# A change to a kernel

A Trainium2 kernel in Tile. Each change is traced through the code before it is run; then its result is given, and at the end why.

## The inputs

From the reference program:

~~~python
D_MODEL = 1024
BATCH = 1
SEQ = 256
DEPTH = 2
CTX_LEN = 256
GRID_W = 64
EPS = 1e-6
N_MOD = 6
A_HEADS = 8
A_DIM = 64
A_QBLOCK = 128
ROPE_THETA = 10000.0
B_HEADS = 8
B_DIM = 128
B_CHUNK = 64
SHORT_CONV = 5
C_WIDTH = 1024
C_BLOCKS = 16
LRU_C = 8.0
N_BRANCH = 3
P_HEADS = 8
P_KEYS = 128
P_EXPERTS = P_KEYS * P_KEYS
P_QDIM = 256
P_TOPK = 16
P_BLOCK = 128
A_QKV = 3 * A_HEADS * 2 * A_DIM
B_QKV = 3 * B_HEADS * B_DIM
IN_SPLITS = (A_QKV, B_QKV, B_HEADS * B_DIM, 2 * B_HEADS, 2 * B_HEADS, C_WIDTH, C_WIDTH, N_BRANCH * D_MODEL)
IN_WIDTH = A_QKV + B_QKV + B_HEADS * B_DIM + 4 * B_HEADS + 2 * C_WIDTH + N_BRANCH * D_MODEL
kernel_name = "hybrid_diffattn_gdn_rglru_peer_prefix_dit"
~~~

The reference program's inputs, by name, type and shape:

~~~text
x: float32 [1, 256, 1024]
c: float32 [1, 1024]
ctx: float32 [1, 256, 1024]
c_ctx: float32 [1024]
w_ada: float32 [2, 1024, 6144]
b_ada: float32 [2, 6144]
norm1_g: float32 [2, 1024]
norm2_g: float32 [2, 1024]
w_in: float32 [2, 1024, 12320]
attn_qn_g: float32 [2, 64]
attn_kn_g: float32 [2, 64]
lam_q1: float32 [2, 64]
lam_k1: float32 [2, 64]
lam_q2: float32 [2, 64]
lam_k2: float32 [2, 64]
attn_sub_g: float32 [2, 128]
gdn_conv_w: float32 [2, 5, 3072]
gdn_a_log: float32 [2, 2, 8]
gdn_dt_bias: float32 [2, 2, 8]
gdn_norm_g: float32 [2, 128]
lru_conv_w: float32 [2, 5, 1024]
lru_conv_b: float32 [2, 1024]
lru_w_r: float32 [2, 2, 16, 64, 64]
lru_b_r: float32 [2, 2, 1024]
lru_w_i: float32 [2, 2, 16, 64, 64]
lru_b_i: float32 [2, 2, 1024]
lru_lambda: float32 [2, 2, 1024]
w_branch: float32 [2, 3, 1024, 1024]
w_out: float32 [2, 1024, 1024]
peer_wq: float32 [2, 1024, 2048]
peer_subkeys: float32 [2, 8, 2, 128, 128]
peer_u: float32 [2, 16384, 1024]
peer_v: float32 [2, 16384, 1024]
~~~

## The kernel

This version passes the check below. Parts that the changes do not touch are left out, as marked.

~~~python
import itertools
import math
from contextlib import ExitStack
import numpy as np
import concourse.bass as bass
from concourse import mybir
F32 = mybir.dt.float32
F32R = mybir.dt.float32r
BF16 = mybir.dt.bfloat16
I32 = mybir.dt.int32
U32 = mybir.dt.uint32
AF = mybir.ActivationFunctionType
ALU = mybir.AluOpType
AX = mybir.AxisListType
PSUM = bass.MemoryType.PSUM
P = 128
NTOK = 512
NC = 256
DEPTH = 2
EPS = 1e-6
CST = {}
_o = 0
# ... lines 23 to 26 left out
CSTW = _o
B_AQ, B_AK, B_AV, B_BQ, B_BK, B_BV, B_Z, B_CX, B_CG, B_MG = 0, 8, 16, 24, 32, 40, 48, 56, 64, 72
class Net:
    def __init__(self, tc, ctx, I, out, dbg=None, stop=None):
        self.tc, self.nc, self.ctx, self.I, self.out = tc, tc.nc, ctx, I, out
        self.dbg, self.stop = dbg or {}, stop
        nc = self.nc
        self.V, self.S, self.T = nc.vector, nc.scalar, nc.tensor
# ... lines 35 to 37 left out
        pool = lambda name, **kw: ctx.enter_context(tc.tile_pool(name=name, reuse_waits="tile", **kw))
        self.cp = pool("cst", bufs=1)
        self.sp = pool("small", bufs=1)
        self.wp = pool("wts", bufs=1)
        self.hp = pool("hid", bufs=1)
        self.par = pool("par", bufs=1)
        self.pp = pool("ps", bufs=1, space=PSUM)
        self.consts()
    def nm(self, s):
        self.uid += 1
        return f"{s}_{self.uid}"
    def t(self, pool, shape, dt=F32, tag=None, bufs=1):
        return pool.tile(shape, dt, name=self.nm(tag), tag=tag, bufs=bufs)
    def mm(self):
        self.nmm += 1
        if self.th and self.nmm % 3 == 0:
            return self.t(self.pp, [P, 512], F32, "acx", 1)
        return self.t(self.pp, [P, 512], F32, "mm", 2)
    def acc(self):
        if self.th == "x":
            return self.px()
        self.nacc += 1
        return self.t(self.pp, [P, 512], F32, "ac" + (self.th or "gx"[self.nacc % 2]), 1)
    def px(self):
        return self.t(self.pp, [P, 512], F32, "p" + (self.th or "x"), 2)
    def pg(self):
        return self.t(self.pp, [P, 512], F32, "pg", 2)
    th, nacc, nmm, l = None, 0, 0, 0
    def dbgout(self, name, ap):
        if name in self.dbg:
            self.nc.sync.dma_start(self.dbg[name], ap)
    def split(self, h, l, src, pool=False):
        self.S.copy(h, src)
        if pool:
            return self.nc.gpsimd.tensor_tensor(l, src, h.bitcast(F32), ALU.subtract)
        return self.V.tensor_tensor(l, src, h.bitcast(F32), ALU.subtract)
    def mm3(self, out, lh, ll, rh, rl, first, last):
        mm = self.T.matmul
        mm(out, lh, rh, start=first, stop=False)
        mm(out, lh, rl, start=False, stop=False)
        mm(out, ll, rh, start=False, stop=last)
    def rsqrt(self, pool, x, tag, n=3):
        V = self.V
        shp = list(x.shape)
        y = self.t(pool, shp, F32, tag + "y", 2)
        s = self.t(pool, shp, F32, tag + "s", 2)
        V.tensor_scalar(y.bitcast(I32), x.bitcast(I32), 1, None, ALU.arith_shift_right)
        V.tensor_scalar(y.bitcast(I32), y.bitcast(I32), -1.0, float(0x5F3759DF), ALU.mult, ALU.add)
        for _ in range(n):
            V.tensor_tensor(s, y, y, ALU.mult)
            V.scalar_tensor_tensor(s, s, -0.5, x, ALU.mult, ALU.mult)
            V.scalar_tensor_tensor(y, s, 1.5, y, ALU.add, ALU.mult)
        return y
    def wblock(self, dram):
        raw = self.t(self.wp, [P, 1024], F32, "wraw", 3)
        self.nc.sync.dma_start(raw, dram)
        self.wturn += 1
        nx = (1, 3)[self.l] if self.wextra else 0
        pool, tag, n = (self.wextra, "x", nx) if self.wturn % (2 + nx) >= 2 else (self.wp, "", 2)
        wh = self.t(pool, [P, 1024], F32R, "wh" + tag, n)
        wl = self.t(pool, [P, 1024], F32R, "wl" + tag, n)
        self.wsum += self.wshare
        onp = self.wsum >= 1.0
        self.wsum -= 1.0 if onp else 0.0
        self.split(wh, wl, raw, onp)
        return wh, wl
    def tblock(self, ps, dram, t0, hl=None, t1=None):
        hh, hlo = hl or (self.hh, self.hl)
        wh, wl = self.wblock(dram)
        for k in range(8):
            s = slice(k * P, (k + 1) * P)
            self.mm3(ps, wh[:, s], wl[:, s], hh[:, k, t0:t1], hlo[:, k, t0:t1], k == 0, k == 7)
    def consts(self):
        nc, V, cp = self.nc, self.V, self.cp
        c = cp.tile([P, CSTW], F32, name="cst")
# ... lines 113 to 115 left out
        self.identR = cp.tile([P, P], F32R, name="identR")
        V.tensor_copy(self.identR, self.C["ident"])
        self.selR = cp.tile([P, 32], F32R, name="selR")
        V.tensor_copy(self.selR, c[:, CST["sel1"][0]:CST["selh"][1]])
        ones = cp.tile([P, P], F32, name="ones")
        V.memset(ones, 1.0)
        self.ones = ones
        self.iota16 = cp.tile([P, 16], BF16, name="iota16")
        V.tensor_copy(self.iota16, self.C["iota16"])
        self.mods = cp.tile([P, 2, 48, 2], F32, name="mods")
    def ada_setup(self):
        nc, V, S = self.nc, self.V, self.S
        self.cs = self.cp.tile([P, 8, 32], F32, name="csil")
        V.memset(self.cs, 0.0)
        cd = self.cp.tile([P, 8, 2], F32, name="cond")
        nc.sync.dma_start(cd, self.I["cond"])
        self.bada = self.cp.tile([P, 2, 48], F32, name="bada")
        nc.sync.dma_start(self.bada, self.I["bada"].rearrange("l p m -> p l m"))
        th = self.cp.tile([P, 8, 2], F32, name="csth")
        S.activation(th, cd, AF.Tanh, scale=0.5)
        V.tensor_scalar(th, th, 0.5, 0.5, ALU.mult, ALU.add)
        V.tensor_tensor(self.cs[:, :, :2], cd, th, ALU.mult)
        self.fold = self.cp.tile([P, 2], F32, name="fold")
        V.tensor_reduce(self.fold, self.C["ident"].rearrange("p (j c) -> p c j", c=32)[:, :2], AX.X, ALU.add)
    def ada(self, l, b):
        T = self.T
        ps = self.mm()
        for k in range(4):
            w = self.t(self.wp, [P, 2, 512], F32, "wraw", 3)
            self.nc.sync.dma_start(w, self.I["wada"][l, b, k])
            for i in range(2):
                j = 2 * k + i
                q = j % 4 * 32
                T.matmul(ps[q:q + 32], self.cs[:, j], w[:, i], start=j < 4, stop=j >= 4)
        row = self.t(self.wp, [P, 512], F32, "wl", 2)
        self.S.copy(row, ps)
        pt = self.mm()[:, :8].rearrange("p (m c) -> p m c", c=2)
        for m in range(4):
            T.matmul(pt[:, m], row[:, m * P:(m + 1) * P], self.fold, start=True, stop=True)
        m = slice(4 * b, 4 * b + 4)
        self.V.tensor_tensor(self.mods[:, l, m], pt, self.bada[:, l, m].unsqueeze(2).to_broadcast([P, 4, 2]), ALU.add)
    def norm_sums(self, pool, x, t0, ks):
        self.r = lambda shape=None, dt=F32: self.t(pool, shape or [P, NTOK], dt, "hr", 8)
        if ks[0] == 0:
            self.nss = self.acc()
        for k in ks:
            self.ssq(x[:, k, t0:], self.nss[:8, :NTOK - t0], self.selR[:, 7:15], k == 0, k == 7)
    def hmod(self, pool, x, gname, l, mshift, mscale, t0):
        V, S = self.V, self.S
        g = self.t(pool, [P, 8], F32, "hg")
        self.nc.sync.dma_start(g, self.I[gname][l])
        A = self.t(pool, [P, 8, 2], F32, "hA")
        s0 = t0 // NC
        V.scalar_tensor_tensor(A[:, :, s0:], self.mods[:, l, 8 * mscale:8 * mscale + 8, s0:], 1.0,
                               g[:, :, None].to_broadcast([P, 8, 2 - s0]), ALU.add, ALU.mult)
        n = NTOK - t0
        rs = self.rowb(0, self.rows_rsqrt(self.nss[:8, :n], n, 1.0 / 1024, EPS), 0, n)
        self.hh = self.t(self.hp, [P, 8, NTOK], F32R, "hh")
        self.hl = self.t(self.hp, [P, 8, NTOK], F32R, "hl")
        for k in range(8):
            h = self.r([P, n])
            V.tensor_tensor(h, x[:, k, t0:], rs, ALU.mult)
            for sgi in range(s0, 2):
                a, b = sgi * NC - t0, (sgi + 1) * NC - t0
                S.activation(h[:, a:b], h[:, a:b], AF.Identity, scale=A[:, k, sgi:sgi + 1],
                             bias=self.mods[:, l, 8 * mshift + k, sgi:sgi + 1])
            self.split(self.hh[:, k, t0:], self.hl[:, k, t0:], h)
    def mixer(self, l, need):
        nc, V, S, T, I = self.nc, self.V, self.S, self.T, self.I
        self.l, self.need = l, need
        self.T0 = 0 if need else NC
        self.mgd = self.tc.dram_tile([P, 24, NTOK], F32, name=self.nm("mg"))
        self.ysd = [self.tc.dram_tile([P, 8, NTOK], F32, name=self.nm(f"ys{k}")) for k in range(3)]
        with ExitStack() as es:
            pool = lambda name: es.enter_context(self.tc.tile_pool(name=self.nm(name), bufs=1, reuse_waits="tile"))
            mp, ring = pool("mx"), pool("ring")
            self.r = lambda shape=None, dt=F32: self.t(ring, shape or [P, NTOK], dt, "t" + self.th, self.RING[self.th])
            self.rg = lambda: self.t(ring, [P, 4, P], F32, "rg", 4)
            self.th = "g"
            self.gdn_gates(mp, l)
            gp = pool("gdn")
            aes = ExitStack()
            ap = self.wextra = aes.enter_context(self.tc.tile_pool(name=self.nm("att"), bufs=1, reuse_waits="tile"))
            self.gated = set()
            gs = [lambda j=j: self.merge_gate(ring, l, j) for j in (*range(16, 24), *range(16))]
            ad = [lambda a=a: self.ada(*a) for a in ([(0, b) for b in range(4, 10)] + [(1, b) for b in range(4)] if l == 0 else [(1, b) for b in range(6, 10)])]
            g = self.gdn(gp, l)
            x = self.chain(*(u for h in range(8) for u in (self.lru_chunk(l, h), self.att_head(ap, l, h))),
                           self.merge_early(aes, pool, ring, l))
            f = self.chain(*(self.calls(us[i:i + 1]) for i in range(24) for us in (gs, ad)))
            self.weave(g, x, f)
            self.th = self.wextra = None
    RING = {"g": 5, "x": 9}
    def gdn(self, gp, l):
        last = iter(())
        for i in range(4):
            cur = self.gdn_group(gp, l, i)
            self.grp = i
            u = None
            while u != "fin":
                v = next(last, None)
                if v:
                    yield v
                u = next(cur)
                yield u
            last = cur
        yield from last
    RATE = [{'in': (0.28, 0.06), 'inv': (0.89, 0.46), 'lev': (0.13, 0.22), 'scan': (0.37, 0.05), 'fin': (1.49, 0), 0: (0.99, 1.0), 1: (0.99, 1.0), 2: (1.0, 0.93), 3: (1.0, 1.0)},
            {'in': (0.12, 0.04), 'inv': (0.89, 0.73), 'lev': (0.06, 0.16), 'scan': (0.43, 0.06), 'fin': (0.92, 0.06), 0: (1.0, 1.1), 1: (0.99, 0.89), 2: (1.0, 1.0), 3: (0.97, 0.98)}]
    @staticmethod
    def chain(*gens):
        for g in gens:
            yield from g
    @staticmethod
    def calls(fs):
        for f in fs:
            f()
            yield
    def weave(self, g, x, f):
        due = [0.0, 0.0]
        for kind in self.units(g, "g"):
            for i, t in enumerate((x, f)):
                due[i] += self.RATE[self.l][kind][i] * self.RATE[self.l][self.grp][i]
                n = int(due[i])
                due[i] -= n
                for _ in zip(range(n), self.units(t, "x")):
                    pass
        for _ in self.units(self.chain(f, x), "x"):
            pass
    def units(self, gen, th):
        while True:
            self.th = th
            u = next(gen, self)
            if u is self:
                return
            yield u
    def merge_gate(self, pool, l, j):
        T0, N = self.T0, NTOK - self.T0
        if j in self.gated:
            return
        self.gated.add(j)
        ps = self.mm()
        self.tblock(ps[:, :N], self.I["win"][l, B_MG + j], T0)
        th = self.t(pool, [P, N], F32, "mth", 1)
        self.S.activation(th, ps[:, :N], AF.Tanh, scale=0.5)
        self.nc.sync.dma_start(self.mgd[:, j, T0:], th)
    def mix_params(self, mp, l):
        nc, V, S, I = self.nc, self.V, self.S, self.I
        ld = lambda name, shape: self._ld(mp, name, shape, l)
        self.qkg = ld("qkg", [P, 2])
        self.subg = ld("subg", [P, 1])
        self.gcw = ld("gcw", [P, 24, 5])
        self.galog = mp.tile([P, 2, 16], F32, name=self.nm("galog"), tag="galog")
        nc.sync.dma_start(self.galog, I["galog"][l].partition_broadcast(P))
        self.na = mp.tile([P, 16], F32, name=self.nm("na"), tag="na")
        S.activation(self.na, self.galog[:, 0], AF.Exp)
        V.tensor_scalar(self.na, self.na, -1.0, None, ALU.mult)
        self.gng = ld("gng", [P, 1])
        self.lcw = ld("lcw", [P, 8, 5])
        self.lcb = ld("lcb", [P, 8])
        self.lb = ld("lb", [P, 8, 4])
        self.llam = ld("llam", [P, 8, 2])
        lam_init = 0.8 - 0.6 * math.exp(-0.3 * l)
        V.tensor_scalar(self.subg, self.subg, 1.0 - lam_init, None, ALU.mult)
        V.tensor_scalar(self.gng, self.gng, 0.5, None, ALU.mult)
        V.tensor_scalar(self.lb, self.lb, 0.5, None, ALU.mult)
        lam4 = self.t(self.wp, [P, 4, 64], F32, "wl", 2)
        nc.sync.dma_start(lam4, I["lam4"][l].partition_broadcast(P))
        e = mp.tile([P, 2], F32, name=self.nm("lame"), tag="lame")
        for i in range(2):
            V.tensor_tensor_reduce(lam4[:, 2 * i], lam4[:, 2 * i], lam4[:, 2 * i + 1], 1.0, 0.0, ALU.mult, ALU.add, e[:, i:i + 1])
        S.activation(e, e, AF.Exp)
        self.nlam = mp.tile([P, 1], F32, name=self.nm("nlam"), tag="nlam")
        V.tensor_tensor(self.nlam, e[:, 1:2], e[:, 0:1], ALU.subtract)
        V.tensor_scalar(self.nlam, self.nlam, -lam_init, None, ALU.add)
        x = mp.tile([P, 8, 2], F32, name=self.nm("spx"), tag="spx")
        V.tensor_scalar(x, self.llam, -1.0, None, ALU.mult)
        sp = mp.tile([P, 8, 2], F32, name=self.nm("lsp"), tag="lsp")
        self.softplus(x, sp)
        self.ch = mp.tile([P, 8, 2], F32, name=self.nm("ch"), tag="ch")
        V.tensor_scalar(self.ch, sp, -4.0, None, ALU.mult)
        self.nch = mp.tile([P, 8, 2], F32, name=self.nm("nch"), tag="nch")
        V.tensor_scalar(self.nch, sp, 4.0, None, ALU.mult)
    def _ld(self, mp, name, shape, l):
        t = mp.tile(shape, F32, name=self.nm(name), tag=name)
        self.nc.sync.dma_start(t, self.I[name][l])
        return t
    def softplus(self, x, p):
        V, S = self.V, self.S
        tmp = self.t(self.wp, [P, 3, *x.shape[1:]], F32, "wl", 2)
        e, z, z2 = (tmp[:, i] for i in range(3))
        S.activation(e, x, AF.Abs)
# ... lines 308 to 312 left out
        V.tensor_scalar(p, z2, 1.0 / 17, None, ALU.mult)
        for k in range(7, 0, -1):
            V.scalar_tensor_tensor(p, p, 1.0 / (2 * k + 1), z2, ALU.add, ALU.mult)
        V.scalar_tensor_tensor(p, p, 1.0, z, ALU.add, ALU.mult)
        V.tensor_scalar(e, x, 0.0, None, ALU.max)
        V.scalar_tensor_tensor(p, p, 2.0, e, ALU.mult, ALU.add)
    def gdn_gates(self, mp, l):
        nc, V, S, T, I = self.nc, self.V, self.S, self.T, self.I
        mk = lambda shape, tag, dt=F32: self.t(mp, shape, dt, tag)
        idt = self.C["ident"]
        raw = self.t(self.wp, [P, 8, 32], F32, "wraw", 3)
        nc.sync.dma_start(raw, I["wba"][l])
        wh, wl = self.t(self.wp, [P, 8, 32], F32R, "wh", 2), self.t(self.wp, [P, 8, 32], F32R, "wl", 2)
        self.split(wh, wl, raw)
        ps = self.mm()
        for k in range(8):
            self.mm3(ps[:32], wh[:, k], wl[:, k], self.hh[:, k], self.hl[:, k], k == 0, k == 7)
        ba = self.r([32, NTOK])
        S.copy(ba, ps[:32])
        pt = self.px().rearrange("p (a b) -> p a b", a=4)
        for c in range(4):
            T.transpose(pt[:, c, :32], ba[:, c * P:(c + 1) * P], idt[:32, :32])
        self.Gn, self.edl, self.bN, self.nbe = mk([P, 4, 16], "Gn"), mk([P, 4, 16], "edl"), mk([P, 4, 16], "bN"), mk([P, 4, 16], "nbe")
        self.nbN, self.nGn = mk([P, 4, 16], "nbN"), mk([P, 4, 16], "nGn")
        S.activation(self.bN, pt[:, :, :16], AF.Tanh, scale=0.5)
        V.tensor_scalar(self.bN, self.bN, 0.5, 0.5, ALU.mult, ALU.add)
        x, eg = mk([P, 4, 16], "gx"), mk([P, 4, 16], "eg")
        V.tensor_tensor(x, pt[:, :, 16:32], self.galog[:, 1:2].to_broadcast([P, 4, 16]), ALU.add)
        sp = mk([P, 4, 16], "gsp")
        self.softplus(x, sp)
        V.tensor_tensor(sp, sp, self.na[:, None, :].to_broadcast([P, 4, 16]), ALU.mult)
        pt = self.px().rearrange("p (a b) -> p a b", a=4)
        for d in range(2):
            T.matmul(pt[:, d, :32].rearrange("p (c h) -> p c h", h=8), self.C[f"inclT{d}"], sp[:, :, 8 * d:8 * d + 8], start=True, stop=True)
        T.matmul(pt[:, 2, :64], self.ones, sp.rearrange("p c h -> p (c h)"), start=True, stop=True)
        for d in range(2):
            S.copy(self.Gn[:, :, 8 * d:8 * d + 8], pt[:, d, :32].rearrange("p (c h) -> p c h", h=8))
        V.tensor_tensor(self.edl, pt[:, 2, :64].rearrange("p (c h) -> p c h", h=16), self.Gn, ALU.subtract)
        pb = self.px()
        for c in range(4):
            T.transpose(pb[:16, c * P:(c + 1) * P], self.Gn[:, c], idt)
        self.Gh, self.Gl = mk([16, NTOK], "Gh", F32R), mk([16, NTOK], "Gl", F32R)
        self.split(self.Gh, self.Gl, pb[:16])
        V.tensor_scalar(self.nbN, self.bN, -1.0, None, ALU.mult)
        V.tensor_scalar(self.nGn, self.Gn, -1.0, None, ALU.mult)
        S.activation(self.edl, self.edl, AF.Exp)
        S.activation(eg, self.Gn, AF.Exp)
        for d in range(2):
            ed = eg[:, :, 8 * d:8 * d + 8]
            if d == 0:
                V.scalar_tensor_tensor(self.nbe[:, :, 0:8], ed, -1.0, self.bN[:, :, 0:8], ALU.mult, ALU.mult)
            else:
                V.tensor_scalar(self.nbe[:, :, 8:16], ed, -1.0, None, ALU.mult)
    def conv(self, ps, w, n, seg0, out, bias=None):
        V = self.V
        ns = 2 - seg0
        xs = self.r([P, n])
        self.S.copy(xs, ps[:, :n])
        x, o = (ap.rearrange("p (s t) -> p s t", s=ns) for ap in (xs, out))
        self.S.activation(out, ps[:, :n], AF.Identity, scale=w[:, 2:3], bias=0.0 if bias is None else bias)
        for j in (0, 1, 3, 4):
            a, b = max(0, 2 - j), min(NC, NC + 2 - j)
            V.scalar_tensor_tensor(o[:, :, a:b], x[:, :, a + j - 2:b + j - 2], w[:, j:j + 1], o[:, :, a:b], ALU.mult, ALU.add)
    def ssq(self, x, ps, sel, first, last):
        n = x.shape[-1]
        sq, qh, ql = self.r([P, n]), self.r([P, n], F32R), self.r([P, n], F32R)
        self.S.activation(sq, x, AF.Square)
        self.split(qh, ql, sq)
        self.T.matmul(ps, sel, qh, start=first, stop=False)
        self.T.matmul(ps, sel, ql, start=False, stop=last)
    def sq_cols(self, x, ps, sel):
        sq = self.r(list(x.shape))
        self.S.activation(sq, x, AF.Square)
        w = sel.shape[-1]
        for c in range(x.shape[-1] // P):
            self.T.matmul(ps[:, c * w:(c + 1) * w], sq[:, c * P:(c + 1) * P], sel, start=True, stop=True)
    def cols_rsqrt(self, ps, scale, eps):
        x = self.t(self.sp, [P, 16], F32, "rqx", 2)[:, :ps.shape[-1]]
        self.V.tensor_scalar(x, ps, scale, eps, ALU.mult, ALU.add)
        return self.rsqrt(self.sp, x, "rq")
    def rowsb(self, y, w):
        n = y.shape[-1] // w
        if w > 1:
            yb = self.r([P, n * P])
            self.S.copy(yb.rearrange("p (c m) -> p c m", m=P // w), y.unsqueeze(2).to_broadcast([P, n * w, P // w]))
        b = self.px()
        for c in range(n):
            lhs = y[:, c:c + 1].to_broadcast([P, P]) if w == 1 else yb[:, c * P:(c + 1) * P]
            self.T.matmul(b[:, c * P:(c + 1) * P], lhs, self.C["ident"], start=True, stop=True)
        return b[:, :n * P]
    def rows_rsqrt(self, ps, n, scale, eps):
        V, S, T = self.V, self.S, self.T
        idt = self.C["ident"]
        c = n // P
        x8 = self.r([8, n])
        S.copy(x8, ps)
        pt = self.px().rearrange("p (a b) -> p a b", a=4)
        for k in range(c):
            T.transpose(pt[:, k, :8], x8[:, k * P:(k + 1) * P], idt[:8, :8])
        x = self.t(self.sp, [P, 4, 8], F32, "rqx", 2)[:, :c]
        V.tensor_scalar(x, pt[:, :c, :8], scale, eps, ALU.mult, ALU.add)
        y = self.rsqrt(self.sp, x, "rq")
        pb = self.px()
        for k in range(c):
            T.transpose(pb[:8, k * P:(k + 1) * P], y[:, k], idt)
        h, lo = self.r([8, n], F32R), self.r([8, n], F32R)
        self.split(h, lo, pb[:8, :n])
        return h, lo
    def rowb(self, row, hl, lo, hi):
        b = self.px()
        h, lw = hl
        n = h.shape[0]
        lhs = self.identR[:n, row:row + 1].to_broadcast([n, P])
        self.T.matmul(b[:, :hi - lo], lhs, h[:, lo:hi], start=True, stop=False)
        self.T.matmul(b[:, :hi - lo], lhs, lw[:, lo:hi], start=False, stop=True)
        return b[:, :hi - lo]
    def gdn_group(self, gp, l, g):
        nc, V, S, T, I = self.nc, self.V, self.S, self.T, self.I
        mk = lambda shape, tag, dt=F32, bufs=1: self.t(gp, shape, dt, tag, bufs)
        idt = self.C["ident"]
        T0 = self.T0
        c0 = T0 // P
        N = NTOK - T0
        v4 = lambda ap: ap.rearrange("p (a b) -> p a b", b=P)
        kT = mk([P, 2, NTOK], "kT")
        kN, vN = mk([P, 2, 4, P], "kN"), mk([P, 2, 4, P], "vN")
# ... lines 439 to 441 left out
        for hh in range(2):
            h = 2 * g + hh
            for w in (1, 0, 2):
                t0 = T0 if w == 0 else 0
                n = NTOK - t0
                if hh == 0 and w == 0:
                    qT = mk([P, 2, N], "qT")
                ps = self.mm()
                self.tblock(ps[:, :n], I["win"][l, (B_BQ, B_BK, B_BV)[w] + h], t0)
                cv, th = self.r([P, n]), self.r([P, n])
                self.conv(ps, self.gcw[:, 8 * w + h], n, t0 // NC, cv)
                S.activation(th, cv, AF.Tanh, scale=0.5)
                if w == 2:
# ... lines 455 to 478 left out
        W, X = mk([P, 16, P], "W"), mk([P, 16, P], "X")
        QK, qg = mk([P, 4, 4 - c0, P], "QK"), mk([P, 4, 4 - c0, P], "qg")
        egl = mk([P, 4, 4], "egl", F32, 2)
        for hh in range(2):
            h = 2 * g + hh
            Ws = []
            for d in range(2):
# ... lines 486 to 488 left out
                E, EG = self.rg(), self.rg()
# ... lines 490 to 522 left out
        slots = mk([P, 16, P], "W")
# ... lines 524 to 528 left out
        for si, d, hh in ((si, d, hh) for si in range(4) for d in range(2) for hh in range(2)):
# ... lines 530 to 536 left out
            R = vN[:, hh, c]
            if d == 0:
                R = sl("R0")
                S.activation(R, vN[:, hh, c], AF.Copy, scale=bc)
            if si:
# ... lines 542 to 544 left out
                R = R2
# ... lines 546 to 589 left out
    def unit_inverse(self, gp, W, X):
# ... lines 591 to 597 left out
        A = self.t(gp, [64, 32, 32], F32, "inv")
# ... lines 599 to 616 left out
    def gdn_levels(self, gp, W, X):
        V, S, T = self.V, self.S, self.T
        idt = self.C["ident"]
        v4 = lambda ap: ap.rearrange("p (a b) -> p a b", a=4)
        H = 64
        lo, up = slice(0, H), slice(H, P)
        small = self.t(gp, [P, 4, 4, H], F32, "inv")
        def pair(hd):
            d = hd % 2
            Wu, Xu = W[:, 4 * hd:4 * hd + 4], X[:, 4 * hd:4 * hd + 4]
            xs, p2 = small[:, 2 * d], small[lo, 2 * d + 1]
            pt = v4(self.pg())
            for c in range(4):
                T.transpose(pt[:, c], Xu[:, c], idt)
            xt = self.rg()
            S.copy(xt, pt)
            B = self.rg()
            V.tensor_tensor(B, Wu, self.C["off64"][:, None, :].to_broadcast([P, 4, P]), ALU.mult)
            yield
            pp = v4(self.pg())
            for c in range(4):
                T.matmul(pp[:, c], B[:, c], xt[:, c], start=True, stop=True)
            p = self.rg()
            S.copy(p, pp)
            yield
            pf, pq = v4(self.pg()), v4(self.acc())
            for c in range(4):
                if d == 0:
                    T.matmul(pf[:, c], Xu[:, c], p[:, c], start=True, stop=True)
                    T.matmul(pq[lo, c, lo], p[lo, c, lo], Xu[lo, c, lo], start=True, stop=True)
                else:
                    T.matmul(pf[:, c], p[:, c], Xu[:, c], start=True, stop=True)
                    T.matmul(pq[up, c, lo], Xu[up, c, up], p[up, c, up], start=True, stop=True)
            if d == 0:
                V.tensor_tensor(xs[lo], Xu[lo, :, lo], pq[lo, :, lo], ALU.add)
                V.tensor_tensor(Xu, xt, pf, ALU.add)
                r22 = lambda c: Xu[up, c, up]
            else:
                V.tensor_tensor(xs[up], xt[up, :, up], pq[up, :, lo], ALU.add)
                V.tensor_tensor(Xu, Xu, pf, ALU.add)
                r22 = lambda c: xs[up, c]
            for c in range(4):
                T.matmul(pq[lo, c, up], Wu[up, c, lo], r22(c), start=True, stop=True)
            S.copy(p2, pq[lo, :, up])
            for c in range(4):
                if d == 0:
                    T.matmul(pq[lo, c, lo], xs[lo, c], p2[:, c], start=True, stop=True)
                else:
                    T.matmul(pq[up, c, lo], p2[:, c], Xu[lo, c, lo], start=True, stop=True)
            if d == 0:
                S.copy(Xu[lo, :, up], pq[lo, :, lo])
            else:
                S.copy(Xu[up, :, lo], pq[up, :, lo])
            yield
# ... lines 671 to 673 left out
    def lru_chunk(self, l, m):
        nc, V, S, T, I = self.nc, self.V, self.S, self.T, self.I
        T0, N = self.T0, NTOK - self.T0
        ps = self.mm()
        self.tblock(ps, I["win"][l, B_CX + m], 0)
        xc, xh, xl = self.r(), self.r(None, F32R), self.r(None, F32R)
        self.conv(ps, self.lcw[:, m], NTOK, 0, xc, self.lcb[:, m:m + 1])
        self.split(xh, xl, xc)
        yield
        raw = self.t(self.wp, [P, 4, P], F32, "wraw", 3)
        nc.sync.dma_start(raw, I["lw"][l, m])
        wh, wl = self.t(self.wp, [P, 4, P], F32R, "wh", 2), self.t(self.wp, [P, 4, P], F32R, "wl", 2)
        self.split(wh, wl, raw)
        th = []
        for j in range(4):
            pg = self.px()
            self.mm3(pg, wh[:, j], wl[:, j], xh, xl, True, True)
            t = self.r()
            S.activation(t, pg, AF.Tanh, scale=0.5, bias=self.lb[:, m, j:j + 1])
            th.append(t)
            if j % 2:
                V.scalar_tensor_tensor(t, t, 1.0, xc, ALU.add, ALU.mult)
        yield
        aa = []
        for d in range(2):
            ch, nch = self.ch[:, m, d:d + 1], self.nch[:, m, d:d + 1]
            a, q, t = self.r(), self.r(), th[2 * d]
            S.activation(a, t, AF.Exp, scale=ch, bias=ch)
            S.activation(t, t, AF.Tanh, scale=nch, bias=nch)
            S.activation(q, a, AF.Square)
            V.scalar_tensor_tensor(t, q, 1.0, t, ALU.add, ALU.mult)
            aa.append(a)
        yield
        pg = self.mm()
        self.tblock(pg[:, :N], I["win"][l, B_CG + m], T0)
        g = self.r([P, N])
        for d in range(2):
            S.activation(th[2 * d], th[2 * d], AF.Sqrt, scale=0.25)
        S.activation(g, pg[:, :N], AF.Gelu_apprx_tanh)
        rv = lambda t, s: t[:, s * NC:(s + 1) * NC][:, ::-1]
        for d in range(2):
            h, b, a = th[2 * d], th[2 * d + 1], aa[d]
            V.tensor_tensor(b, b, h, ALU.mult)
            if d == 0:
                V.tensor_tensor_scan(h, a, b, 0.0, ALU.mult, ALU.add)
            else:
                V.tensor_tensor_scan(rv(h, 0), rv(a, 0), rv(b, 0), 0.0, ALU.mult, ALU.add)
                V.tensor_tensor_scan(rv(h, 1), rv(a, 1), rv(b, 1), h[:, 0:1], ALU.mult, ALU.add)
        V.tensor_tensor(th[0][:, T0:], th[0][:, T0:], th[2][:, T0:], ALU.add)
        V.tensor_tensor(g, g, th[0][:, T0:], ALU.mult)
        nc.sync.dma_start(self.ysd[2][:, m, T0:], g)
        yield
    def att_head(self, ap, l, h):
        nc, V, S, T, I = self.nc, self.V, self.S, self.T, self.I
        mk = lambda shape, tag, dt=F32, bufs=1: self.t(ap, shape, dt, tag, bufs)
        idt = self.C["ident"]
        T0, N = self.T0, NTOK - self.T0
        raw = mk([P, 2, NTOK], "araw")
# ... lines 732 to 769 left out
        for sg in range(T0 // NC, 2):
# ... lines 771 to 773 left out
            for qi in range(2):
# ... lines 775 to 795 left out
                qs = slice(qi * P, (qi + 1) * P)
                self.split(ah[:, :kc, qs], al[:, :kc, qs], pt[:, :kc])
                yield
            po = self.px()[:, :NC]
            for c in range(kc):
                cs = slice(c * P, (c + 1) * P)
                self.mm3(po, vh[:, cs], vl[:, cs], ah[:, c], al[:, c], c == 0, c == kc - 1)
            S.copy(oA[:, sg * NC:(sg + 1) * NC], po)
        so = self.acc()
        self.sq_cols(oA[:, T0:], so, self.ones[:, :1])
        rs = self.cols_rsqrt(so[:, :nq], 1.0 / P, EPS)
        y = self.r([P, N])
        V.scalar_tensor_tensor(y, oA[:, T0:], self.subg, self.rowsb(rs, 1), ALU.mult, ALU.mult)
        nc.sync.dma_start(self.ysd[0][:, h, T0:], y)
        yield
    def merge_early(self, aes, pool, ring, l):
        nc, V, I = self.nc, self.V, self.I
        T0, N = self.T0, NTOK - self.T0
        aes.close()
        self.wextra = None
        mp = pool("mge")
        self.yad = {}
        for k in (2, 0):
            self.yad[k] = self.tc.dram_tile([P, 8, N], F32, name=self.nm("yad"))
            yh, yl = (self.t(mp, [P, 8, N], F32R, t, NTOK // N) for t in ("yh", "yl"))
            for c in range(8):
                raw = self.r([P, N])
                nc.sync.dma_start(raw, self.ysd[k][:, c, T0:])
                self.split(yh[:, c], yl[:, c], raw)
                if c % 4 == 3:
                    yield
            for d in range(8):
                self.merge_gate(ring, l, 8 * k + d)
                th = self.r([P, N])
                nc.sync.dma_start(th, self.mgd[:, 8 * k + d, T0:])
                pb = self.mm()[:, :N]
                self.tblock(pb, I["wbr"][l, k, d], 0, (yh, yl))
                V.scalar_tensor_tensor(th, th, 1.0, pb, ALU.add, ALU.mult)
                nc.sync.dma_start(self.yad[k][:, d], th)
                yield
    def merge(self, l, x, npool):
        nc, V, S, I = self.nc, self.V, self.S, self.I
        T0, N = self.T0, NTOK - self.T0
        with self.tc.tile_pool(name=self.nm("mg"), bufs=1, reuse_waits="tile") as p:
            mk = lambda shape, tag, dt=F32, bufs=1: self.t(p, shape, dt, tag, bufs)
            ya = mk([P, 8, N], "ya")
            pair = lambda: (mk([P, 8, N], "yh", F32R, 2), mk([P, 8, N], "yl", F32R, 2))
            for d in range(8):
                nc.sync.dma_start(ya[:, d], self.yad[2][:, d])
            yh, yl = pair()
            for c in range(8):
                raw = mk([P, N], "yraw", F32, 3)
                nc.sync.dma_start(raw, self.ysd[1][:, c, T0:])
                self.split(yh[:, c], yl[:, c], raw)
            for d in range(8):
                pb = (self.mm, self.acc)[d % 2]()
                y0 = mk([P, N], "y0", F32, 2)
                nc.sync.dma_start(y0, self.yad[0][:, d])
                V.tensor_tensor(ya[:, d], ya[:, d], y0, ALU.add)
                th = mk([P, N], "mth", F32, 4)
                nc.sync.dma_start(th, self.mgd[:, 8 + d, T0:])
                self.tblock(pb[:, :N], I["wbr"][l, 1, d], 0, (yh, yl))
                V.scalar_tensor_tensor(th, th, 1.0, pb[:, :N], ALU.add, ALU.mult)
                V.tensor_tensor(ya[:, d], ya[:, d], th, ALU.add)
            yh, yl = pair()
            for c in range(8):
                self.split(yh[:, c], yl[:, c], ya[:, c])
            gt = mk([P, 8, 2], "mgt")
            V.tensor_scalar(gt[:, :, T0 // NC:], self.mods[:, l, 16:24, T0 // NC:], 0.5, None, ALU.mult)
            for d in range(8):
                ps = self.mm()
                self.tblock(ps[:, :N], I["wout"][l, d], 0, (yh, yl))
                self.residual(ps[:, :N], x[:, d], gt[:, d], T0)
                self.norm_sums(npool, x, T0, [d])
    def residual(self, src, x, gate, T0):
        end = T0 + src.shape[-1]
        for sg in range(T0 // NC, -(-end // NC)):
            a, b = max(T0, sg * NC), min(end, (sg + 1) * NC)
            self.V.scalar_tensor_tensor(x[:, a:b], src[:, a - T0:b - T0], gate[:, sg:sg + 1], x[:, a:b], ALU.mult, ALU.add)
    def peer(self, l, T0, x):
        GA = 0 if T0 else P
        N = NTOK - T0 - GA
        gd = self.tc.dram_tile([N // self.TS, P, P, self.TS], F32, name=self.nm("gate"))
        hd = self.tc.dram_tile([self.REARLY[l], P, N], F32, name=self.nm("early"))
        with self.tc.tile_pool(name=self.nm("gel"), bufs=1, reuse_waits="tile") as gl:
            ga = rows = None
# ... lines 882 to 885 left out
            with self.tc.tile_pool(name=self.nm("rt"), bufs=1, reuse_waits="tile") as rp:
                tops = self.tops(rp, l, T0, N, ga)
                with self.tc.tile_pool(name=self.nm("sc"), bufs=1, reuse_waits="tile") as rs:
                    self.route(rs, l, T0, N, gd, gl, hd, ga, rows, *tops)
            with self.tc.tile_pool(name=self.nm("pv"), bufs=1, reuse_waits="tile") as vp:
                self.experts(vp, gl, l, T0, N, gd, hd, x, rows)
    def paced(self, rows, ins, n):
        for _ in range(n if rows else 0):
            with self.tc.issue_after(ins.ins):
                next(rows, None)
            self.rowsdone += 1
    REARLY = (80, 64)
    TS = 32
    def expert_h(self, gl, l, j, T0, N):
        ps = self.mm()[:, :N]
        self.tblock(ps, self.I["u"][l, j], T0, None, T0 + N)
        e = self.t(gl, [P, N], F32, "ge", 4)
        self.S.activation(e, ps, AF.Gelu_apprx_tanh)
        return e
    def early(self, gl, l, T0, N, hd, n):
        self.wshare = 0.0
        for j in range(self.jearly, min(self.REARLY[l], self.jearly + n)):
            self.nc.gpsimd.dma_start(hd[j], self.expert_h(gl, l, j, T0, N))
        self.jearly += n
        self.wshare = 0.0
    def top16(self, vals, idx, src, work):
        V = self.V
        V.max(vals[:, 0:8], src)
        V.max_index(idx[:, 0:8], vals[:, 0:8], src)
        V.match_replace(work, vals[:, 0:8], src, -3.0e38)
        V.max(vals[:, 8:16], work)
        V.max_index(idx[:, 8:16], vals[:, 8:16], work)
    def tops(self, tp, l, T0, N, ga):
        with self.tc.tile_pool(name=self.nm("wq"), bufs=1, reuse_waits="tile") as rp:
            return self.queries(tp, rp, l, T0, N, ga)
    def queries(self, tp, rp, l, T0, N, ga):
        nc, V, S, T, I = self.nc, self.V, self.S, self.T, self.I
        mk = lambda shape, tag, dt=F32, bufs=1: self.t(rp, shape, dt, tag, bufs)
        idt = self.C["ident"]
        A = NTOK - T0
        NG = A // P
# ... lines 927 to 964 left out
    def route(self, rp, l, T0, N, gd, gl, hd, ga, rows, tv, ti, rsN):
        nc, V, S, T, I = self.nc, self.V, self.S, self.T, self.I
        mk = lambda shape, tag, dt=F32, bufs=1: self.t(rp, shape, dt, tag, bufs)
        idt, iota = self.C["ident"], self.C["iota"]
        A = NTOK - T0
        NG = A // P
# ... lines 971 to 1048 left out
    EV = 8
    OV = 2
    def gates(self, vp, N, gd, j):
        gt = self.t(vp, [P, N // self.TS, 4, self.TS], F32, "pgt", 2)
        self.nc.sync.dma_start(gt, gd[:, :, j:j + 4].rearrange("c i j n -> i c j n"))
        return gt
    def expert_terms(self, vp, gl, l, j, T0, N, hd, gt):
        nc, I = self.nc, self.I
        mk = lambda shape, tag, dt=F32, bufs=1: self.t(vp, shape, dt, tag, bufs)
# ... lines 1058 to 1066 left out
        raw = mk([P, 1024], "vraw", F32, 3)
# ... lines 1068 to 1071 left out
    VB = (4, 4)
    FETCHED = 6
    def fetch(self, gl, l, ga):
        nc, V, S, I = self.nc, self.V, self.S, self.I
# ... lines 1076 to 1078 left out
        self.gacc = acc
        def row(table, k):
            r = self.t(gl, [P, 1024], F32, "grow", self.FETCHED)
            nc.gpsimd.indirect_dma_start(r, None, table, bass.IndirectOffsetOnAxis(ap=ix[:, k:k + 1], axis=0))
            return r
# ... lines 1084 to 1097 left out
    def experts(self, vp, gl, l, T0, N, gd, hd, x, rows):
        nc, V, S, T = self.nc, self.V, self.S, self.T
        mk = lambda shape, tag, dt=F32, bufs=1: self.t(vp, shape, dt, tag, bufs)
        E, NT = self.REARLY[l], N // P
# ... lines 1102 to 1109 left out
        LOOK = 1
# ... lines 1111 to 1113 left out
        for i in range(-LOOK, P):
# ... lines 1115 to 1125 left out
            for t, b in enumerate(banks):
                ts = slice(t * P, (t + 1) * P)
                for half, ps in enumerate(b):
                    c = slice(half * 512, half * 512 + 512)
                    self.mm3(ps, ah[:, ts], al[:, ts], vh[:, c], vl[:, c], i == 0, i == P - 1)
        for _ in rows or ():
            pass
        sums = []
# ... lines 1134 to 1147 left out
    def run(self):
        nc = self.nc
        xd = self.tc.dram_tile([P, 8, NTOK], F32, name="xres")
        self.ada_setup()
        stop = self.stop
        pool = lambda n: self.tc.tile_pool(name=self.nm(n), bufs=1, reuse_waits="tile")
        es = ExitStack()
        x = self.t(es.enter_context(pool("x")), [P, 8, NTOK], F32, "x")
        nc.sync.dma_start(x, self.I["xT"])
        for l in range(DEPTH):
            need = l < DEPTH - 1
            T0 = 0 if need else NC
            self.nmm = self.nacc = self.wturn = 0
            with pool("nrm1") as p:
                self.norm_sums(p, x, 0, range(8))
                if l == 0:
                    for b in range(4):
                        self.ada(l, b)
                    self.mix_params(self.par, l)
                else:
                    nc.sync.dma_start(xd, x)
                    self.ada(l, 4)
                    self.ada(l, 5)
                self.hmod(p, x, "n1g", l, 0, 1, 0)
            es.close()
            self.mixer(l, need)
            for k in range(3):
                self.dbgout(f"ys{l}{k}", self.ysd[k])
            if stop == f"mix{l}":
                return
            x = self.t(es.enter_context(pool("x")), [P, 8, NTOK], F32, "x")
            nc.sync.dma_start(x, self.I["xT"] if l == 0 else xd)
            if need:
                self.mix_params(self.par, l + 1)
            with pool("nrm2") as p:
                self.merge(l, x, p)
                self.dbgout(f"xm{l}", x)
                self.ada(l, 10)
                self.ada(l, 11)
                self.hmod(p, x, "n2g", l, 3, 4, T0)
            if stop == f"xm{l}":
                es.close()
                return
            self.peer(l, T0, x)
            self.dbgout(f"x{l}", x)
        es.close()
def build(tc, I, out, dbg=None, stop=None):
    with ExitStack() as ctx:
        net = Net(tc, ctx, I, out, dbg, stop)
        net.run()
def prepare(i):
    f = lambda a: np.ascontiguousarray(a)
    L, D = DEPTH, 1024
    A = {}
    kc = lambda w: w.reshape(8, P, w.shape[1] // P, P).transpose(2, 1, 0, 3).reshape(w.shape[1] // P, P, 8 * P)
    col = lambda v, n: v.reshape(L, n, P).transpose(0, 2, 1)
    X = np.concatenate([i["ctx"][0], i["x"][0]], 0)
    A["xT"] = X.T.reshape(8, P, NTOK).transpose(1, 0, 2)
    A["cond"] = np.stack([i["c_ctx"], i["c"][0]]).reshape(2, 8, P).transpose(2, 1, 0)
    A["wada"] = i["w_ada"].reshape(L, 4, 2, P, 12, 512).transpose(0, 4, 1, 3, 2, 5)
    A["bada"] = col(i["b_ada"], 48)
    A["n1g"], A["n2g"] = col(i["norm1_g"], 8), col(i["norm2_g"], 8)
    w = i["w_in"]
    ba = slice(7168, 7200)
    wn = np.concatenate([w[:, :, :7168], w[:, :, 7200:]], 2)
    A["win"] = np.stack([kc(wn[l]) for l in range(L)])
    A["wba"] = w[:, :, ba].reshape(L, 8, P, 32).transpose(0, 2, 1, 3)
    A["qkg"] = np.stack([np.tile(i["attn_qn_g"], (1, 2)), np.tile(i["attn_kn_g"], (1, 2))], 2)
    A["subg"] = i["attn_sub_g"][:, :, None]
# ... lines 1217 to 1222 left out
    lb = np.stack([i["lru_b_r"][:, 0], i["lru_b_i"][:, 0], i["lru_b_r"][:, 1], i["lru_b_i"][:, 1]], 2)
    A["lb"] = lb.reshape(L, 8, P, 4).transpose(0, 2, 1, 3)
    A["llam"] = i["lru_lambda"].reshape(L, 2, 8, P).transpose(0, 3, 2, 1)
    lw = np.zeros((L, 8, P, 4, P), np.float32)
    for j, (n, d) in enumerate((("lru_w_r", 0), ("lru_w_i", 0), ("lru_w_r", 1), ("lru_w_i", 1))):
        b = i[n][:, d].reshape(L, 8, 2, 64, 64)
# ... lines 1229 to 1265 left out
    put("cos", np.tile(np.cos(a64), (2, 1)))
    put("sin", np.tile(np.sin(a64), (2, 1)))
    A["cst"] = c
    return {k: f(v) for k, v in A.items()}
def kernel(**inputs):
# ... lines 1271 to 1275 left out
    aps = {k: nc.dram_tensor(f"in_{k}", a.shape, mybir.dt.from_np(a.dtype), kind="ExternalInput").ap() for k, a in arrays.items()}
    out = nc.dram_tensor("out_0", (P, 8, NC), F32, kind="ExternalOutput").ap()
# ... lines 1278 to 1283 left out
~~~

## The check

Each version is built for the chip and then run in the instruction-level simulator with its race detector on. The run must end, and the outputs must be finite and agree with the reference within bounds. A version can fail by a data race, a semaphore race, a deadlock, NaN or inf, wrong values, a read of memory that it has not written, or a refusal by the build. The simulator fills memory that was never written with NaN and refuses most reads of bytes that still belong to an earlier tile. Tile gives a tile its slot at its first write; tiles of one tag take their slots in the order in which the code first writes them, while other ready work may be reordered; a deadlock over slots is found when the kernel is built. The race detector takes semaphore waits and drains, with what follows from them, as order. Queue order serves between TensorE's matmuls and transposes, except in the row-tile case below; on another engine it does not order a compute instruction's write after an earlier compute instruction's read, whatever the distance. It also counts as data races, when nothing orders them, two engines on one PSUM bank and 32-partition quadrant, reads included; two matmuls from different row tiles of one tiling mode into one bank and quadrant; and two Pool instructions in which different Q7 cores both read or both write the same 16 partitions, the cores being counted from each operand's start partition. A wait on an engine's compute instruction covers its earlier compute instructions. Most reads of SBUF or PSUM bytes last written under another tensor's name are refused, padding included.

## Change 1, to the kernel above

~~~diff
--- before.py
+++ after.py
@@ -88,7 +88,13 @@
             V.scalar_tensor_tensor(s, s, -0.5, x, ALU.mult, ALU.mult)
             V.scalar_tensor_tensor(y, s, 1.5, y, ALU.add, ALU.mult)
         return y
+    pre = None
+    def preload(self, dram):
+        self.pre = self.wblock(dram)
     def wblock(self, dram):
+        if self.pre:
+            w, self.pre = self.pre, None
+            return w
         raw = self.t(self.wp, [P, 1024], F32, "wraw", 3)
         self.nc.sync.dma_start(raw, dram)
         self.wturn += 1
@@ -137,11 +143,11 @@
         V.tensor_tensor(self.cs[:, :, :2], cd, th, ALU.mult)
         self.fold = self.cp.tile([P, 2], F32, name="fold")
         V.tensor_reduce(self.fold, self.C["ident"].rearrange("p (j c) -> p c j", c=32)[:, :2], AX.X, ALU.add)
-    def ada(self, l, b):
+    def ada(self, l, b, pool=None):
         T = self.T
         ps = self.mm()
         for k in range(4):
-            w = self.t(self.wp, [P, 2, 512], F32, "wraw", 3)
+            w = self.t(pool, [P, 2, 512], F32, "adaw", 8) if pool else self.t(self.wp, [P, 2, 512], F32, "wraw", 3)
             self.nc.sync.dma_start(w, self.I["wada"][l, b, k])
             for i in range(2):
                 j = 2 * k + i
@@ -160,7 +166,7 @@
             self.nss = self.acc()
         for k in ks:
             self.ssq(x[:, k, t0:], self.nss[:8, :NTOK - t0], self.selR[:, 7:15], k == 0, k == 7)
-    def hmod(self, pool, x, gname, l, mshift, mscale, t0):
+    def hmod(self, pool, x, gname, l, mshift, mscale, t0, fill):
         V, S = self.V, self.S
         g = self.t(pool, [P, 8], F32, "hg")
         self.nc.sync.dma_start(g, self.I[gname][l])
@@ -170,6 +176,9 @@
                                g[:, :, None].to_broadcast([P, 8, 2 - s0]), ALU.add, ALU.mult)
         n = NTOK - t0
         rs = self.rowb(0, self.rows_rsqrt(self.nss[:8, :n], n, 1.0 / 1024, EPS), 0, n)
+        with self.tc.issue_after(self.lastrow.ins):
+            for b in fill:
+                self.ada(l, b)
         self.hh = self.t(self.hp, [P, 8, NTOK], F32R, "hh")
         self.hl = self.t(self.hp, [P, 8, NTOK], F32R, "hl")
         for k in range(8):
@@ -198,7 +207,7 @@
             ap = self.wextra = aes.enter_context(self.tc.tile_pool(name=self.nm("att"), bufs=1, reuse_waits="tile"))
             self.gated = set()
             gs = [lambda j=j: self.merge_gate(ring, l, j) for j in (*range(16, 24), *range(16))]
-            ad = [lambda a=a: self.ada(*a) for a in ([(0, b) for b in range(4, 10)] + [(1, b) for b in range(4)] if l == 0 else [(1, b) for b in range(6, 10)])]
+            ad = [lambda a=a: self.ada(*a) for a in ([(0, b) for b in range(6, 10)] + [(1, b) for b in range(4)] if l == 0 else [(1, b) for b in range(6, 10)])]
             g = self.gdn(gp, l)
             x = self.chain(*(u for h in range(8) for u in (self.lru_chunk(l, h), self.att_head(ap, l, h))),
                            self.merge_early(aes, pool, ring, l))
@@ -316,14 +325,16 @@
         V.scalar_tensor_tensor(p, p, 1.0, z, ALU.add, ALU.mult)
         V.tensor_scalar(e, x, 0.0, None, ALU.max)
         V.scalar_tensor_tensor(p, p, 2.0, e, ALU.mult, ALU.add)
+    def gate_weights(self, l):
+        raw = self.t(self.wp, [P, 8, 32], F32, "wraw", 3)
+        self.nc.sync.dma_start(raw, self.I["wba"][l])
+        self.wba = self.t(self.wp, [P, 8, 32], F32R, "wh", 2), self.t(self.wp, [P, 8, 32], F32R, "wl", 2)
+        self.split(*self.wba, raw)
     def gdn_gates(self, mp, l):
         nc, V, S, T, I = self.nc, self.V, self.S, self.T, self.I
         mk = lambda shape, tag, dt=F32: self.t(mp, shape, dt, tag)
         idt = self.C["ident"]
-        raw = self.t(self.wp, [P, 8, 32], F32, "wraw", 3)
-        nc.sync.dma_start(raw, I["wba"][l])
-        wh, wl = self.t(self.wp, [P, 8, 32], F32R, "wh", 2), self.t(self.wp, [P, 8, 32], F32R, "wl", 2)
-        self.split(wh, wl, raw)
+        wh, wl = self.wba
         ps = self.mm()
         for k in range(8):
             self.mm3(ps[:32], wh[:, k], wl[:, k], self.hh[:, k], self.hl[:, k], k == 0, k == 7)
@@ -424,7 +435,7 @@
         n = h.shape[0]
         lhs = self.identR[:n, row:row + 1].to_broadcast([n, P])
         self.T.matmul(b[:, :hi - lo], lhs, h[:, lo:hi], start=True, stop=False)
-        self.T.matmul(b[:, :hi - lo], lhs, lw[:, lo:hi], start=False, stop=True)
+        self.lastrow = self.T.matmul(b[:, :hi - lo], lhs, lw[:, lo:hi], start=False, stop=True)
         return b[:, :hi - lo]
     def gdn_group(self, gp, l, g):
         nc, V, S, T, I = self.nc, self.V, self.S, self.T, self.I
@@ -833,20 +844,21 @@
                 V.scalar_tensor_tensor(th, th, 1.0, pb, ALU.add, ALU.mult)
                 nc.sync.dma_start(self.yad[k][:, d], th)
                 yield
-    def merge(self, l, x, npool):
+    def merge(self, l, x, xd, npool):
         nc, V, S, I = self.nc, self.V, self.S, self.I
         T0, N = self.T0, NTOK - self.T0
         with self.tc.tile_pool(name=self.nm("mg"), bufs=1, reuse_waits="tile") as p:
             mk = lambda shape, tag, dt=F32, bufs=1: self.t(p, shape, dt, tag, bufs)
             ya = mk([P, 8, N], "ya")
             pair = lambda: (mk([P, 8, N], "yh", F32R, 2), mk([P, 8, N], "yl", F32R, 2))
+            yh, yl = pair()
+            for c in range(8):
+                raw = mk([P, N], "yraw", F32, 8 * NC // N)
+                nc.sync.dma_start(raw, self.ysd[1][:, c, T0:])
+                self.split(yh[:, c], yl[:, c], raw)
             for d in range(8):
                 nc.sync.dma_start(ya[:, d], self.yad[2][:, d])
-            yh, yl = pair()
-            for c in range(8):
-                raw = mk([P, N], "yraw", F32, 3)
-                nc.sync.dma_start(raw, self.ysd[1][:, c, T0:])
-                self.split(yh[:, c], yl[:, c], raw)
+            nc.sync.dma_start(x, xd)
             for d in range(8):
                 pb = (self.mm, self.acc)[d % 2]()
                 y0 = mk([P, N], "y0", F32, 2)
@@ -1153,7 +1165,8 @@
         pool = lambda n: self.tc.tile_pool(name=self.nm(n), bufs=1, reuse_waits="tile")
         es = ExitStack()
         x = self.t(es.enter_context(pool("x")), [P, 8, NTOK], F32, "x")
-        nc.sync.dma_start(x, self.I["xT"])
+        for k in range(8):
+            nc.sync.dma_start(x[:, k], self.I["xT"][:, k])
         for l in range(DEPTH):
             need = l < DEPTH - 1
             T0 = 0 if need else NC
@@ -1162,13 +1175,13 @@
                 self.norm_sums(p, x, 0, range(8))
                 if l == 0:
                     for b in range(4):
-                        self.ada(l, b)
+                        self.ada(l, b, p)
                     self.mix_params(self.par, l)
                 else:
                     nc.sync.dma_start(xd, x)
-                    self.ada(l, 4)
-                    self.ada(l, 5)
-                self.hmod(p, x, "n1g", l, 0, 1, 0)
+                self.gate_weights(l)
+                self.preload(self.I["win"][l, B_BK])
+                self.hmod(p, x, "n1g", l, 0, 1, 0, (4, 5))
             es.close()
             self.mixer(l, need)
             for k in range(3):
@@ -1176,15 +1189,13 @@
             if stop == f"mix{l}":
                 return
             x = self.t(es.enter_context(pool("x")), [P, 8, NTOK], F32, "x")
-            nc.sync.dma_start(x, self.I["xT"] if l == 0 else xd)
-            if need:
-                self.mix_params(self.par, l + 1)
             with pool("nrm2") as p:
-                self.merge(l, x, p)
+                self.merge(l, x, self.I["xT"] if l == 0 else xd, p)
                 self.dbgout(f"xm{l}", x)
-                self.ada(l, 10)
-                self.ada(l, 11)
-                self.hmod(p, x, "n2g", l, 3, 4, T0)
+                if need:
+                    self.mix_params(self.par, l + 1)
+                self.preload(self.I["wq"][l, 0])
+                self.hmod(p, x, "n2g", l, 3, 4, T0, (10, 11))
             if stop == f"xm{l}":
                 es.close()
                 return
~~~

### Trace

1. Hunks in order.
- `preload`/`wblock`: one stored `(wh, wl)` pair; tags "wraw" (3), "wh" (2), "wl" (2).
- `ada(pool)`: weights may go to a new tag "adaw", 8 × 4 KiB. `row` stays in "wl".
- `hmod(fill)`: `ada` calls under `issue_after(self.lastrow.ins)`, before the `hh` writes.
- `ad` list: (0,4) and (0,5) dropped.
- `gate_weights`: the `wba` load and split move out of `gdn_gates`; "wraw", "wh", "wl".
- `rowb`: stores `lastrow`.
- `merge`: new `xd` argument, split first, "yraw" 8·NC/N buffers, x loaded inside.
- `run`: x loaded in 8 pieces, `mix_params` moved after `merge`, `gate_weights` and `preload` before `hmod`.

2. `preload` pairing. At nrm1 it fetches `I["win"][l, B_BK]`. `gdn_gates` does not call `wblock`. The first `tblock` of `gdn_group` has g=0, hh=0 and w=1 from `(1, 0, 2)`, hence `B_BK + 0`. `weave` draws from g first, and x and f only after a yield of g. The yields of `gdn_group` are left out, so whether one precedes that `tblock` is not visible here. The nrm2 preload of `wq[l, 0]` is consumed in left-out `queries`, and this is not guessed at. The initial values of `wextra` and `wsum` lie in left-out `__init__` lines.

3. Modulation columns. `ada(l, b)` writes `mods[:, l, 4b:4b+4]`. The n1g call uses mshift 0 and mscale 1, columns 0..15, so b = 0..3. At layer 0 these run before `hmod`; at layer 1 they come from layer 0's `ad` list. Blocks 4 and 5 give columns 16..23, first read in `merge` by `self.mods[:, l, 16:24]`. The n2g call uses columns 24..39, b = 6..9, run inside the mixer. Blocks 10 and 11 give 40..47, used later. Every block is still issued once, before its reader in the code.

4. `lastrow`. `rowb` runs in `hmod` just before `issue_after(self.lastrow.ins)`, so the attribute exists. The edge points from an earlier matmul to later TensorE work, forward in program order. No cycle arises from it alone.

5. `merge`. x is written whole by `nc.sync.dma_start(x, xd)` before `residual` and `norm_sums` read it. `xd` at layer 1 was stored from the old x at the top of that layer. The parameter tile x here is a fresh tile. `mix_params` for layer 1 now follows `merge`; `merge` reads no `par` tile in its printed lines. "yraw" goes from 3 × 2 KiB to 4 × 2 KiB at N = 512 and from 3 × 1 KiB to 8 × 1 KiB at N = 256; growth is 2 and 5 KiB. The total cannot be formed because the constant widths are left out.

6. "adaw" is 32 KiB in the nrm1 pool. Beside it: x 16 KiB, "hr" 8 × 2 KiB = 16, "wraw" 12, "wh" 8, "wl" 8, hid 32: 124 KiB before constants and parameters, against about 208 KiB usable, as the Trainium skill's SBUF page states. No suspicion remains from what is visible.

7. Slots of "wl" at nrm1. Which tiles are live when the fill runs? The tag has 2 slots. In code order at layer 0 the writes are rows of ada 0..3, `lam4`, the softplus tmp, then `gate_weights`' wl, `preload`'s wl, then row of ada 4, row of ada 5. The earlier tiles are all read by work already in the code, so they free. `preload` uses `wp`, provided `wextra` is falsy: at layer 1 `mixer` set it to None; at layer 0 its start value is unseen.

The `gate_weights` tile W1 has its last readers in `gdn_gates`: `self.mm3(ps[:32], wh[:, k], wl[:, k], ...)`. The preload tile W2 has its last readers in the first `tblock` of `gdn_group`. Both are after `hmod` in the code. So when `self.S.copy(row, ps)` of ada 4 asks for a "wl" slot, W1 holds one and W2 the other. The row copy must follow the release of W1 or W2.

8. Can W1's readers run ahead of the row? They need `hh` and `hl`, which need mods 0..15 and `rs`, none of them from ada 4 or 5. So the operands become ready. The question is then the PSUM tile, `ps = self.mm()`.

Count `nmm` at layer 0, reset to 0: ada 0..3 take two each, giving 8. The fill takes 4: ps4 is 9, pt4 is 10, ps5 is 11, pt5 is 12. `self.th` is None there, since `mixer` ends with `self.th = self.wextra = None` and the class default is None, so all use "mm" with 2 slots. In `gdn_gates`, th is "g" and nmm becomes 13; 13 % 3 = 1, so its tile is "mm" too, not "acx".

At layer 1: reset to 0, fill gives 1..4, the gate tile is 5; 5 % 3 = 2, again "mm".

9. First-write order of "mm": ps4, pt4, ps5, pt5, gate ps. The first write of pt4 is `T.matmul(pt[:, m], row[:, m * P:(m + 1) * P], self.fold, ...)`, which reads row 4. Row 4 awaits a "wl" slot. The gate tile may be first written only after pt4, since tiles of one tag take slots in code order. Hence: row 4 awaits W1's release; W1's release awaits the gate matmuls; these await the gate ps; it awaits pt5, ps5 and pt4; pt4 awaits row 4. A closed ring.

Does W2's release break it? Its readers are the K-block matmuls into a later `self.mm()`: nmm 14 at layer 0 (14 % 3 = 2, "mm"), also behind pt4. At layer 1 nmm 6 gives 6 % 3 = 0, "acx", a different tag, but layer 0 is met first. There W2's readers stay stuck too. The ring holds on every schedule at layer 0.

10. Does nrm2 have the same ring? There only the preload pair is held, one of two "wl" slots; rows 10 and 11 can share the other in turn, the second after the first is read by its matmuls. That place closes.

11. The old code: the gate tile was allocated inside `gdn_gates` after the rows had been read, and no preload held a slot. So two rows in "wl" always found a free one; the new long-lived pair removes that.

12. Weighing. The certain fault is the slot ring of step 9 between "wl" and "mm" at layer 0's first `hmod`, independent of timing, and discovered when slots are assigned at build. The unseen points (the preload in `queries`, the start values) could only matter past it, save an odd initial `wextra`. The forecast is a deadlock at build.

Verdict before the run: it deadlocks (chance of passing: 5 in 100).

### Result

The version deadlocked.

~~~text
DeadlockException: Deadlock detected!
Tile qkg_1976_10534 (needed by I-10535, InstDMACopy from kernel.py::310) is waiting for a slot of tag 'qkg' of pool 'par' (bufs=1); all of that tag's slots are held by qkg_57_279.
Tile subg_1977_10536 (needed by I-10537, InstDMACopy from kernel.py::310) is waiting for a slot of tag 'subg' of pool 'par' (bufs=1); all of that tag's slots are held by subg_58_281.
Tile gcw_1978_10538 (needed by I-10539, InstDMACopy from kernel.py::310) is waiting for a slot of tag 'gcw' of pool 'par' (bufs=1); all of that tag's slots are held by gcw_59_283.
Tile galog_1979_10540 (needed by I-10541, InstDMACopy from kernel.py::278) is waiting for a slot of tag 'galog' of pool 'par' (bufs=1); all of that tag's slots are held by galog_60_285.
Tile gng_1981_10545 (needed by I-10546, InstDMACopy from kernel.py::310) is waiting for a slot of tag 'gng' of pool 'par' (bufs=1); all of that tag's slots are held by gng_62_290.
Tile lcw_1982_10547 (needed by I-10548, InstDMACopy from kernel.py::310) is waiting for a slot of tag 'lcw' of pool 'par' (bufs=1); all of that tag's slots are held by lcw_63_292.
Tile lcb_1983_10549 (needed by I-10550, InstDMACopy from kernel.py::310) is waiting for a slot of tag 'lcb' of pool 'par' (bufs=1); all of that tag's slots are held by lcb_64_294.
Tile lb_1984_10551 (needed by I-10552, InstDMACopy from kernel.py::310) is waiting for a slot of tag 'lb' of pool 'par' (bufs=1); all of that tag's slots are held by lb_65_296.
Tile wl_97_404 (needed by I-405, InstTensorCopy from kernel.py::157) is waiting for a slot of tag 'wl' of pool 'wts' (bufs=2); all of that tag's slots are held by wl_77_340, wl_80_346.
Tile wraw_103_425 (needed by I-426, InstDMACopy from kernel.py::151) is waiting for a slot of tag 'wraw' of pool 'wts' (bufs=3); all of that tag's slots are held by wraw_100_413, wraw_101_417, wraw_102_421.
[cut]
~~~

## Trying a fix

Steps 7 to 9 found it. By order of names, `wl_97_404` is row 4; `wl_77_340` and `wl_80_346` are the gate and preload tiles. `wraw_103_425` waits behind ada 5's loads; `par` waits on stuck readers. The message is cut. Row needs a tag without held tiles.

~~~diff
--- before.py
+++ after.py
@@ -154,5 +154,5 @@
                 q = j % 4 * 32
                 T.matmul(ps[q:q + 32], self.cs[:, j], w[:, i], start=j < 4, stop=j >= 4)
-        row = self.t(self.wp, [P, 512], F32, "wl", 2)
+        row = self.t(self.wp, [P, 512], F32, "wraw", 3)
         self.S.copy(row, ps)
         pt = self.mm()[:, :8].rearrange("p (m c) -> p m c", c=2)
~~~

Every "wraw" tile is read by work that precedes the next request for its slot, in the splits or in `ada`, so row 4 gets a slot while both "wl" tiles stay held. The row takes 2 KiB of a 4 KiB slot, so space does not grow. `softplus` in `gdn_gates` follows the gate matmuls and can take their slot. What remains is the order of the preload's use in left-out lines, and the SBUF total; both look likely to hold. Chance of passing: 85 in 100.

The patched version passed the check.

The run confirms that the build no longer deadlocks and that the simulator's check passes; the patched version was not run on a chip. The patch cures the fault, keeps every part of the change, and mends each call of `ada` in one line. It gives up room for weight loads: each row now takes one of the three "wraw" slots. The pass also bears out the guesses made with the patch about the left-out lines and the space total, for this check.

## Why change 1 failed

The rule, stated in the check, is that tiles of one tag are first written in code order, so a wait for a slot must not end in work queued behind the waiting tile in another tag. In the kernel before the change the gate weights were split inside `gdn_gates`, and no pair was held across the `row` line, so a "wl" slot came free from earlier work.

On a chip. The build stops while the instructions are being ordered, so no program exists and nothing reaches a chip.

The trace in hindsight. The forecast was right. Step 9 decided it, and the counts of `nmm` in steps 8 and 9 hold.

Step 11 is false in "after the rows had been read": at layer 0 the old `ad` list ran blocks 4 to 9 in `weave`, after `self.gdn_gates(mp, l)`. The conclusion there, that no preload held a slot, stands.

Step 7's doubt about `wextra` is settled for the build that failed: both holders belong to pool 'wts'. Step 2 leaves the `wq` preload open, and step 10 assumes its reader in left-out `queries`; the patched version keeps that preload and passes.

To carry over. When weights are loaded early into a small tag and held across other code, list every tile of that tag first written in between, and check that for each of them at least one slot can come free: a holder whose last reader does not queue, directly or through another tag's first-write order, behind the tile that waits.
